# A change to a kernel

A Trainium2 kernel in Tile. Each change is traced through the code before it is run; then its result is given, and at the end why.

## The inputs

From the reference program:

~~~python
D_MODEL = 1024
BATCH = 1
SEQ = 256
DEPTH = 2
GRID_W = 64
CTX_LEN = 256
EPS = 1e-6
N_BRANCH = 3
M_HEADS = 4
M_DH = 128
M_WIDTH = M_HEADS * M_DH
M_CHUNK = 128
M_CONV = 3
M_FGATE_BIAS_LO = 3.0
M_FGATE_BIAS_HI = 6.0
A_HEADS = 8
A_NOPE = 64
A_ROPE = 32
A_VDIM = 64
A_QRANK = 384
A_KVRANK = 256
A_WIDTH = A_HEADS * A_VDIM
ATT_SCALE = (A_NOPE + A_ROPE) ** -0.5
Q_BLOCK = 128
ROPE_THETA = 10000.0
G_GROUPS = 4
G_CHUNK = 128
G_WIDTH = 512
G_DG = G_WIDTH // G_GROUPS
N_GROUPS = 4
EXP_PER_GROUP = 4
N_EXPERTS = N_GROUPS * EXP_PER_GROUP
TOP_K = 2
D_EXPERT = 512
IN_SPLIT = (M_WIDTH, M_WIDTH, M_WIDTH, M_WIDTH, 4 * M_HEADS, A_QRANK, A_KVRANK, A_ROPE,
            G_WIDTH, G_WIDTH, D_MODEL, D_MODEL, D_MODEL)
D_IN = sum(IN_SPLIT)
kernel_name = 'hybrid_mlstm_mla_gmlp_hmoe_diffusion_block'
~~~

The reference program's inputs, by name, type and shape:

~~~text
x: float32 [1, 256, 1024]
c: float32 [1, 1024]
ctx: float32 [1, 256, 1024]
c_ctx: float32 [1024]
w_ada: float32 [2, 1024, 6144]
b_ada: float32 [2, 6144]
norm1: float32 [2, 1024]
norm2: float32 [2, 1024]
final_norm: float32 [1024]
w_in: float32 [2, 1024, 6832]
m_conv: float32 [2, 3, 1024]
m_gate_b: float32 [2, 16]
m_norm: float32 [2, 512]
a_qnorm: float32 [2, 384]
a_wuq: float32 [2, 384, 768]
a_kvnorm: float32 [2, 256]
a_wukv: float32 [2, 256, 1024]
g_ws: float32 [2, 4, 128, 128]
g_bs: float32 [2, 4, 128]
g_vnorm: float32 [2, 512]
w_pa: float32 [2, 512, 1024]
w_pb: float32 [2, 512, 1024]
w_pc: float32 [2, 512, 1024]
w_out: float32 [2, 1024, 1024]
r_group: float32 [2, 1024, 4]
r_group_b: float32 [2, 4]
r_expert: float32 [2, 1024, 16]
r_expert_b: float32 [2, 16]
e_w1: float32 [2, 16, 1024, 512]
e_w3: float32 [2, 16, 1024, 512]
e_w2: float32 [2, 16, 512, 1024]
~~~

## The kernel

This version passes the check below. Parts that the changes do not touch are left out, as marked.

~~~python
from contextlib import ExitStack
import numpy as np
import concourse.bass as bass
import concourse.tile as tile
from concourse import mybir
from concourse.bass import ds
from concourse.masks import make_identity
from concourse._compat import with_exitstack
F32 = mybir.dt.float32
F32R = mybir.dt.float32r
BF16 = mybir.dt.bfloat16
I32 = mybir.dt.int32
AF = mybir.ActivationFunctionType
ALU = mybir.AluOpType
AX = mybir.AxisListType
PSUM = bass.MemoryType.PSUM
DRAM = bass.MemoryType.DRAM
P = 128
D = 1024
KT = 8
TC = 256
T = 512
EPS = 1e-6
NE = 16
DE = 512
NH = 4
AH = 8
ASC = 96 ** -0.5
BIG = float(2 ** 20)
SEGS = ((0, 0, TC), (1, TC, T))
C_BADA, C_N1, C_N2, C_CONV, C_QN, C_KVN, C_MN, C_GVN, C_MGB, C_FN, NVEC = 0, 48, 56, 64, 88, 91, 93, 97, 101, 102, 110
O_MQ, O_MK, O_MV, O_MO, O_MG, O_AQ, O_AKV, O_AKR, O_GU, O_GV, O_BRA, O_BRB, O_BRC = (
    0, 512, 1024, 1536, 2048, 2064, 2448, 2704, 2736, 3248, 3760, 4784, 5808)
PRE0 = 20
HMIX = 3
POOL0 = 0
DVEPT = 1
AHEAD0 = 0
LATE = 2
LATER = 16
TAIL = 4
START1 = 8
WHO0 = "00010011"
WHO1 = "00100000"
POST0 = 20
PRE1 = 18
FIRST0 = ["b2"]*4+["a"]*4
RING0 = ["h"]*8+["w"]*2+["wa"]*2
FIRST1 = []
RING1 = ["h","h","h","h","w","wa","a","a","a"]
YSPLIT = 32
PK = 2
START0 = 18
WHO = "1212101210121222"
TAGS = dict(a=9, w=2, wa=2, wh=2, wl=2, h=8, t2=4, e1=2, e2=2, cz=2, b2=6, ad=1)
SMALL = dict(r8=2, rt=2, gkr=1, mx=4, ars=4, ge=2, dn=2, oh=9, A=2, eq=2, eqm=2, tb=2)
class Ctx:
    def t(self, shape, dt, tag, name=None):
        return self.sb.tile(shape, dt, name=name or tag, tag=tag, bufs=TAGS[tag])
    def s(self, shape, dt, tag, name=None):
        return self.sp.tile(shape, dt, name=name or tag, tag=tag, bufs=SMALL.get(tag, 1))
    def mm(self):
        return self.pm.tile([P, 512], F32, name="mm", tag="mm")
    def bank(self, shape, name):
        return self.ps.tile(shape, F32, name=name, tag="sm")
def preload(g, after, func):
    with g.tc.issue_after(after.ins):
        g.nc.scalar.preload_act_table(func)
def mm3(nc, ps, lh, ll, rh, rl, first, last):
    nc.tensor.matmul(ps, lh, rh, start=first, stop=False)
    nc.tensor.matmul(ps, lh, rl, start=False, stop=False)
    return nc.tensor.matmul(ps, ll, rh, start=False, stop=last)
ROWS = dict(a=4, b2=1, cz=1, t2=1, e2=1)
def unit_rows(tag):
    return ROWS.get(tag, 2)
def split_from(g, hi, lo, src, eng=None):
    g.nc.scalar.activation(hi, src, AF.Copy)
    (eng or g.nc.vector).tensor_tensor(lo, src, hi.bitcast(F32), op=ALU.subtract)
class Pipe:
    def __init__(self, g, tags, look, hl_tags):
        self.g, self.tags, self.look, self.hl_tags = g, tags, look, hl_tags
        self.units, self.items, self.raws, self.ready = [], [], [], []
        self.pos = self.hl_i = self.pool = self.ahead = 0
    def add(self, key, parts, kt, nk, kind=""):
        tag = self.tags(len(self.units))
        nk = min(unit_rows(tag), nk)
        u = len(self.units)
        self.units.append((tag, [p[kt * P:(kt + nk) * P] for p in parts], nk))
        step = 2 if kind != "raw" else nk
        for o in range(0, nk, step):
            self.items.append((key, kt + o, min(step, nk - o), u, o, kind))
        return nk
    def add_matrix(self, key, parts, K, kind=""):
        kt = 0
        while kt < K:
            kt += self.add(key, parts, kt, K - kt, kind)
    def load(self, n):
        g = self.g
        while len(self.raws) < min(n, len(self.units)):
            tag, parts, nk = self.units[len(self.raws)]
            raw = g.t([P, unit_rows(tag), 512], F32, tag, "wraw")
            off = 0
            for src in parts:
                w = src.shape[-1]
                g.nc.sync.dma_start(raw[:, 0:nk, off:off + w], src.rearrange("(k p) f -> p k f", p=P))
                off += w
            self.raws.append((raw, off))
    def fill(self, n):
        g = self.g
        while len(self.ready) < min(n, len(self.items)):
            _, _, nk, u, o, kind = self.items[len(self.ready)]
            self.load(u + 1 + self.ahead)
            raw, w = self.raws[u]
            if kind == "raw":
                self.ready.append(raw)
                continue
            if self.hl_tags[self.hl_i % len(self.hl_tags)] == "a":
                t = g.t([P, 2, 2, 512], F32R, "a", "whl")
                hi, lo = t[:, 0], t[:, 1]
            else:
                hi, lo = g.t([P, 2, 512], F32R, "wh", "whi"), g.t([P, 2, 512], F32R, "wl", "wlo")
            self.hl_i += 1
            if kind == "kv":
                for kk in range(nk):
                    split_from(g, hi[:, kk, :].rearrange("p (s h c) -> p h s c", s=2, c=64),
                               lo[:, kk, :].rearrange("p (s h c) -> p h s c", s=2, c=64),
                               raw[:, o + kk, :].rearrange("p (h s c) -> p h s c", s=2, c=64))
            else:
                eng = g.nc.gpsimd if self.pool and self.hl_i % self.pool == 0 else None
                split_from(g, hi[:, 0:nk, 0:w], lo[:, 0:nk, 0:w], raw[:, o:o + nk, 0:w], eng)
            self.ready.append((hi, lo))
    def peek(self):
        return self.items[self.pos][0]
    def next(self, key):
        self.fill(self.pos + 1 + self.look)
        k, kt, nk = self.items[self.pos][0:3]
        assert k == key, (k, key)
        r = self.ready[self.pos]
        self.ready[self.pos] = None
        self.pos += 1
        return kt, nk, r
    def matrix(self, key, K):
        kt = 0
        while kt < K:
            k0, nk, r = self.next(key)
            assert k0 == kt
            yield kt, nk, r
            kt += nk
            if self.g.ticking:
                tick(self.g)
            early(self.g)
def sweep(nk, n, last):
    return [(kk, c) for c in range(n) for kk in range(nk)] if last else [(kk, c) for kk in range(nk) for c in range(n)]
def fm_group(g, key, K, nch, rhs, ncols, evac):
    ps = [g.mm() for _ in range(nch)]
    for kt, nk, (hi, lo) in g.pipe.matrix(key, K):
        for kk, c in sweep(nk, nch, kt + nk == K):
            k = kt + kk
            rh, rl = rhs(k, c)
            cs = slice(c * P, (c + 1) * P)
            mm3(g.nc, ps[c][:, 0:ncols[c]], hi[:, kk, cs], lo[:, kk, cs], rh, rl, k == 0, k == K - 1)
    for c in range(nch):
        evac(c, ps[c][:, 0:ncols[c]])
def tm_group(g, key, K, tiles, lhs, evac):
    ps = [g.mm() for _ in tiles]
    for kt, nk, (hi, lo) in g.pipe.matrix(key, K):
        for kk, i in sweep(nk, len(tiles), kt + nk == K):
            k = kt + kk
            lh, ll = lhs(k, tiles[i])
            mm3(g.nc, ps[i], lh, ll, hi[:, kk, :], lo[:, kk, :], k == 0, k == K - 1)
    for i, t in enumerate(tiles):
        evac(t, ps[i])
def ada_load(g, l, gi, tag):
    n = 1 if tag == "a" else 2
    res = []
    for kp in range(n):
        raw = g.t([P, KT // n, 256], F32, tag, "adw")
        kr = D // n
        g.nc.sync.dma_start(raw, g.w_ada[l][kp * kr:(kp + 1) * kr, gi * 256:(gi + 1) * 256].rearrange("(k p) f -> p k f", p=P))
        res += [raw[:, kk, :] for kk in range(KT // n)]
    return res
class Ada:
    def __init__(self, g, l, pieces):
        self.g, self.l, self.pieces, self.n = g, l, pieces, 0
    def step(self, raws=None):
# ... lines 186 to 192 left out
        for k in range(KT):
            r = 32 * (k % 4)
            nc.tensor.matmul(self.ps[r:r + 32, :], g.sc62[:, k, 30 - 2 * j:62 - 2 * j], raws[k],
                             start=(j == 0 and k < 4), stop=(j == n - 1 and k >= 4))
        self.n += 1
        if self.n < n:
# ... lines 199 to 205 left out
        while i < n:
            m = i
            while m + 1 < n and self.pieces[m + 1] == self.pieces[m] + 1:
                m += 1
            a, b = 2 * self.pieces[i], 2 * self.pieces[m] + 2
# ... lines 211 to 215 left out
def tick(g, n=1):
    for _ in range(n):
        if g.pending:
            b = g.pending[0]
            b.step()
            if b.n == len(b.pieces):
                g.pending.pop(0)
def early(g):
    if g.first:
        g.first.pop(0)()
def norm_sums(g, xcols, width, dve_busy=False):
# ... lines 227 to 229 left out
    for i in range(n):
        sq = g.t([P, 512], F32, "t2", "sq")
        if i % 2 == 0 or dve_busy:
            nc.scalar.activation(sq[:, 0:width], xcols[i], AF.Square)
# ... lines 234 to 238 left out
def norm_rstd(g, xcols, width, dim, ss=None, between=None):
# ... lines 240 to 242 left out
    ss = ss or norm_sums(g, xcols, width)
    sp = g.t([P, 512], F32, "t2", "sp")
    nc.vector.tensor_copy(sp[0:32 * ng, 0:width], ss[0:32 * ng, 0:width])
    pt = g.bank([P, 4], "sst")
# ... lines 247 to 254 left out
    for i in range(nt):
        nc.tensor.matmul(rr[:, i * P:(i + 1) * P], rs[:, i:i + 1].to_broadcast([P, P]), g.ident, start=True, stop=True)
    return rr, rs
def modulation(g, l, which, A):
    nc = g.nc
    sh, sc, nv = (0, 8, C_N1) if which == 1 else (24, 32, C_N2)
    def scale(k, n):
        nc.vector.scalar_tensor_tensor(A[:, k:k + n, :], g.ada[l][:, sc + k:sc + k + n, :], 1.0,
                                       g.vec[l][:, nv + k:nv + k + n, None].to_broadcast([P, n, 2]), op0=ALU.add, op1=ALU.mult)
    return A, lambda k, s: g.ada[l][:, sh + k, s:s + 1], scale
def norm_mixer(g, l, between=None):
    nc = g.nc
    rr, _ = norm_rstd(g, [g.xT[:, k, :] for k in range(KT)], T, D, g.ss, between)
    g.ss = None
    A, B, scale = modulation(g, l, 1, g.s([P, KT, 2], F32, "A"))
    def chunk(k):
        if k % 2 == 0:
            scale(k, 2)
        u = g.t([P, 512], F32, "t2", "u")
        if l and k % HMIX:
            nc.vector.tensor_tensor(u, g.xT[:, k, :], rr, op=ALU.mult)
            for s, a, b in SEGS:
# ... lines 277 to 285 left out
def h_cols(g, k, a, b):
    return g.h[k][:, 0, a:b], g.h[k][:, 1, a:b]
R_LO, R_HI = slice(64, 96), slice(96, 128)
def rotate(g, dst, src):
    nc = g.nc
    t1 = g.s([P, 256], F32, "rt")
    nc.vector.tensor_tensor(t1[R_LO, :], src[R_LO, :], g.rope[R_LO, 0, :], op=ALU.mult)
    t2 = g.s([P, 256], F32, "rt")
    nc.vector.tensor_tensor(t2[R_LO, :], src[R_HI, :], g.rope[R_HI, 1, :], op=ALU.mult)
    nc.vector.tensor_tensor(dst, t1[R_LO, :], t2[R_LO, :], op=ALU.add)
def attention_proj(g, l):
    nc = g.nc
# ... lines 298 to 302 left out
    def ev1(c, ps):
        if c < 3:
            nc.scalar.activation(aqr[:, c, 0:wq], ps, AF.Copy)
        else:
            nc.vector.tensor_copy(g.gkr, ps)
# ... lines 308 to 312 left out
    def normed(raw, rr, n, width, col):
        if n * width <= 1024:
            hl = g.t([P, 2, n, width], F32R, "a", "nhl")
            hi, lo = hl[:, 0], hl[:, 1]
        else:
            hi, lo = [g.t([P, n, width], F32R, "a", "nhl") for _ in range(2)]
        for c in range(n):
            u = g.t([P, 512], F32, "t2", "u")
            nc.vector.scalar_tensor_tensor(u[:, 0:width], raw[:, c, 0:width], g.vec[l][:, col + c:col + c + 1],
                                           rr[:, 0:width], op0=ALU.mult, op1=ALU.mult)
            split_from(g, hi[:, c, 0:width], lo[:, c, 0:width], u[:, 0:width])
        return hi, lo
    rr, _ = norm_rstd(g, [aqr[:, c, 0:wq] for c in range(3)], wq, 384)
    qh, ql = normed(aqr, rr, 3, wq, C_QN)
    rr, _ = norm_rstd(g, [akr[:, c, :] for c in range(2)], T, 256)
# ... lines 328 to 337 left out
    def uq(gi):
        def evq(c, ps):
            dst = qT(gi * 4 + c)
            lc = TC - q0
            if lc:
                nc.scalar.activation(dst[0:96, 0:lc], ps[0:96, 0:lc], AF.Copy)
            nc.scalar.activation(dst[0:64, lc:wq], ps[0:64, lc:wq], AF.Copy)
            rotate(g, dst[R_LO, lc:wq], ps[:, lc:wq])
        fm_group(g, ("uq", gi), 3, 4,
                 lambda k, c: (qh[:, k, 0:wq], ql[:, k, 0:wq]), [wq] * 4, evq)
# ... lines 348 to 351 left out
        _, _, (hi, lo) = g.pipe.next(("ukv", gi))
# ... lines 353 to 368 left out
    for kt in kt_:
        nc.gpsimd.tensor_copy(kt[R_LO, :, :], g.gkr[R_LO, None, :].to_broadcast([32, 4, 512]))
    if l == 0:
        nc.vector.memset(qt_[1][0:1, 0, 0:1], 0.0)
    yb = g.t([P, 4, 512], F32, "a", "yb")
    for gi in range(2):
# ... lines 375 to 379 left out
def attention(g, l, hp, qT, kT, va, yb):
# ... lines 381 to 383 left out
    for qt in range(q0, 4):
# ... lines 385 to 388 left out
        for h in (2 * hp, 2 * hp + 1):
# ... lines 390 to 402 left out
            for j in range(nk):
                nc.tensor.transpose(pt[:, j, :], pr[:, j * P:(j + 1) * P], g.ident)
            pts.append(g.t([P, 4, P], F32, "e2", "pts"))
            if h % 2 and DVEPT:
                nc.vector.tensor_copy(pts[-1][:, 0:nk, :], pt[:, 0:nk, :])
            else:
# ... lines 409 to 416 left out
def mlstm_gates(g, l):
# ... lines 418 to 422 left out
    for j in range(4):
        nc.tensor.matmul(gT[:, j, 0, :], gr[:, j * P:(j + 1) * P], g.ident[0:16, 0:8], start=True, stop=True)
        t = perm[j]
        nc.tensor.matmul(gT[:, j, 1, :], gr[:, t * P:(t + 1) * P], g.ident[0:16, 8:16], start=True, stop=True)
    gS = g.s([P, 4, 2, 8], F32, "gS")
    nc.vector.tensor_copy(gS, gT)
    e = g.s([P, 4, 2, 4], F32, "ge", "ge1")
    last = nc.scalar.activation(e, gS[:, :, :, 4:8], AF.Abs)
    with g.tc.issue_after(last.ins):
        nc.scalar.preload_act_table_set("natural_log_exp_and_others")
    e2 = g.s([P, 4, 2, 4], F32, "ge", "ge2")
    nc.scalar.activation(e2, e, AF.Exp, scale=-1.0)
    e3 = g.s([P, 4, 2, 4], F32, "ge", "ge3")
    nc.scalar.activation(e3, e2, AF.Ln, bias=1.0)
    lf = g.s([P, 4, 2, 4], F32, "lf")
    nc.vector.scalar_tensor_tensor(lf.rearrange("p a b c -> p (a b) c"),
# ... lines 439 to 452 left out
    for j in range(4):
        nc.tensor.matmul(pa[0:8, j, :], az[:, 0, j, :], g.ident, start=True, stop=False)
        nc.tensor.matmul(pa[0:8, j, :], az[:, 1, j, :], g.anti, start=False, stop=True)
    pe = g.bank([P, 4], "pe")
# ... lines 457 to 460 left out
    be = g.s([8, 4], F32, "be")
# ... lines 462 to 468 left out
    dg = g.s([8, 2, 4, 8], F32, "dg")
    i8 = g.ident[0:8, None, 0:8].to_broadcast([8, 4, 8])
    nc.vector.tensor_tensor(dg[:, 0], i8, mp[:, 0:4, None].to_broadcast([8, 4, 8]), op=ALU.mult)
    nc.vector.tensor_tensor(dg[:, 1], i8, Mr[:, :, P - 1:P].to_broadcast([8, 4, 8]), op=ALU.mult)
# ... lines 473 to 477 left out
    for j in range(4):
        nc.tensor.matmul(pM[:, j].rearrange("p b c -> p (b c)"), Mr[:, j, :], g.ident[0:8, 0:8], start=True, stop=True)
    Mt = g.s([P, 4, 2, 4], F32, "Mt")
    nc.vector.tensor_copy(Mt, pM)
    pM2 = g.bank([P, 4, 4], "pM2")
    nc.tensor.matmul(pM2, g.anti, Mt[:, :, 1, :], start=True, stop=True)
    M = g.s([P, 4, 2, 4], F32, "M")
# ... lines 485 to 487 left out
    for j in range(4):
        nc.tensor.matmul(pR[0:8, j, :], M[:, j].rearrange("p b c -> p (b c)"), g.ident, start=True, stop=True)
    nM = g.s([8, 4, P], F32, "r8", "nM")
    nc.vector.tensor_scalar(nM, pR[0:8], -1.0, None, op0=ALU.mult)
# ... lines 492 to 504 left out
    def evac(c, ps):
        col = C_CONV + which * 4 + c
        wt = lambda tap: g.vec[l][:, col + 8 * tap:col + 8 * tap + 1]
        z = y[:, c, lo_t:T]
        nc.scalar.activation(z, ps, AF.Copy, scale=wt(1))
        for s, x0, x1 in segs:
            x0, x1 = x0 - lo_t, x1 - lo_t
            nc.vector.scalar_tensor_tensor(z[:, x0 + 1:x1], ps[:, x0:x1 - 1], wt(0), z[:, x0 + 1:x1], op0=ALU.mult, op1=ALU.add)
            nc.vector.scalar_tensor_tensor(z[:, x0:x1 - 1], ps[:, x0 + 1:x1], wt(2), z[:, x0:x1 - 1], op0=ALU.mult, op1=ALU.add)
# ... lines 514 to 536 left out
        pt = g.bank([P, 4, P], "pt")
# ... lines 538 to 541 left out
def mlstm(g, l, gates, qc, kc, ktok, v1):
# ... lines 543 to 546 left out
    ST = {}
# ... lines 548 to 550 left out
    for j in range(4):
        for d in range(2):
# ... lines 553 to 570 left out
            if need_out:
# ... lines 572 to 582 left out
                W = g.t([P, NH, P], F32, "e1", "W")
                for h in range(NH):
                    last = nc.scalar.activation(W[:, h, :], pw[:, h, :], AF.Exp, bias=a_[:, j, d, h:h + 1])
                PT = g.t([P, NH, P], F32, "e1", "PT")
# ... lines 587 to 616 left out
def out_tiles(l):
    return range(4) if l == 0 else range(2, 4)
# ... lines 619 to 621 left out
    tiles = out_tiles(l)
# ... lines 623 to 633 left out
def group_squares(g, ms, src, tiles):
    nc = g.nc
    for t in tiles:
        sq = g.t([P, 4, P], F32, "t2", "sqg")
        v = src(t)
        nc.vector.tensor_tensor(sq, v, v, op=ALU.mult)
        nc.vector.tensor_reduce(ms[:, t, :], sq, axis=AX.X, op=ALU.add)
def gmlp(g, l, gv, gu, ms, after):
    nc = g.nc
    tiles = out_tiles(l)
# ... lines 644 to 653 left out
    sl = ms[:, :, tiles[0]:, :]
    with g.tc.issue_after(last.ins):
        last = nc.scalar.activation(sl, sl, AF.Sqrt, scale=1.0 / P, bias=g.eps)
    nc.vector.reciprocal(sl, sl)
    ms = ms[:, 0]
    yc = g.t([P, 4, 512], F32, "a", "yc")
    for t in tiles:
# ... lines 661 to 663 left out
        for c in range(4):
            nc.tensor.matmul(ps[:, c, :], v[:, c, :], gws[:, c, :], start=True, stop=True)
        y = g.t([P, 4, P], F32, "t2", "yg")
        ts_ = slice(t * P, (t + 1) * P)
        for c in range(4):
# ... lines 669 to 671 left out
def mlstm_out(g, l, hs, smo, ms, after):
    nc = g.nc
    tiles = out_tiles(l)
    with g.tc.issue_after(after.ins):
        nc.scalar.activation(smo[:, tiles[0]:, :], smo[:, tiles[0]:, :], AF.Sigmoid)
    ya = g.t([P, 4, 512], F32, "a", "ya")
    for t in tiles:
        y = g.t([P, NH, P], F32, "t2", "ym")
        nc.vector.tensor_tensor(y, hs[:, t], ms[:, t, :, None].to_broadcast([P, NH, P]), op=ALU.mult)
        nc.vector.tensor_tensor(y, y, smo[:, t, :].rearrange("p (h c) -> p h c", c=P), op=ALU.mult)
        pt = g.bank([P, 4, P], "pt")
        for c in range(4):
            nc.tensor.transpose(pt[:, c, :], y[:, c, :], g.ident)
        for c in range(4):
            nc.scalar.activation(ya[:, c, t * P:(t + 1) * P], pt[:, c, :], AF.Copy, scale=g.vec[l][:, C_MN + c:C_MN + c + 1])
    return ya
def hi_lo(g, wd, name):
    if wd == T:
        return [g.t([P, 4, T], F32R, "a", name) for _ in range(2)]
    t = g.t([P, 2, 4, wd], F32R, "a", name)
    return t[:, 0], t[:, 1]
def branch(g, l, off, yx, y, mode, yHL=None):
# ... lines 694 to 699 left out
    for half in range(2):
        sg = [None] * 4
        def ev(c, ps, half=half):
            sg[c] = g.t([P, 512], F32, "b2", "sg")
            last = nc.scalar.activation(sg[c][:, 0:wd], ps, AF.Sigmoid)
            if mode == 2 and half == 1 and c == 3:
                preload(g, last, AF.Sqrt)
        o = off + half * 512
        fm_group(g, ("br", o), KT, 4, lambda k, c: h_cols(g, k, lo_t, T), [wd] * 4, ev)
        def ev2(c, ps, half=half):
            dst = y[half][:, c, 0:wd]
            if mode == 0:
                nc.vector.tensor_tensor(dst, ps, sg[c][:, 0:wd], op=ALU.mult)
            else:
                t = g.t([P, 512], F32, "cz", "bt")
                nc.vector.tensor_tensor(t[:, 0:wd], ps, sg[c][:, 0:wd], op=ALU.mult)
                if mode == 1:
                    nc.vector.tensor_tensor(dst, dst, t[:, 0:wd], op=ALU.add)
                else:
                    nc.vector.tensor_tensor(t[:, 0:wd], dst, t[:, 0:wd], op=ALU.add)
                    split_from(g, yHL[half][0][:, c, 0:wd], yHL[half][1][:, c, 0:wd], t[:, 0:wd])
# ... lines 721 to 740 left out
def mixer(g, l):
# ... lines 742 to 764 left out
        def modulate(i):
            b = Ada(g, 0, (i, 4 + i))
            for gi in b.pieces:
                b.step(raws[gi])
        chunk = norm_mixer(g, l, lambda: modulate(0))
        def pair(i):
            if i:
                modulate(i)
            chunk(2 * i)
            chunk(2 * i + 1)
# ... lines 775 to 806 left out
    if l == 0:
        z = g.t([P, 512], F32, "cz", "zeros")
        nc.gpsimd.memset(z, 0.0)
        for i in range(4):
            nc.gpsimd.dma_start(g.fsum[i * P:(i + 1) * P, :].rearrange("p (q f) -> p q f", q=2), z[:, None, :].to_broadcast([P, 2, 512]))
    lo_t = 0 if l == 0 else TC
    wd = T - lo_t
    segs = [s for s in SEGS if s[1] >= lo_t]
    for half in range(2):
        def ev(c, ps, half=half):
            j = half * 4 + c
            for s, x0, x1 in segs:
                nc.vector.scalar_tensor_tensor(g.xT[:, j, x0:x1], ps[:, x0 - lo_t:x1 - lo_t], g.ada[l][:, 16 + j, s:s + 1],
                                               g.xT[:, j, x0:x1], op0=ALU.mult, op1=ALU.add)
# ... lines 821 to 825 left out
def first_argmax(g, o, v, vmax, shape, tag):
    nc = g.nc
    n = len(shape) - 2
    e = g.s([P, 4] + shape[2:], F32, tag)[:, 0:shape[1]]
    w4 = g.w4[:, None, :] if n == 1 else g.w4[:, None, None, :]
    nc.vector.tensor_tensor(e, v, vmax.to_broadcast(shape), op=ALU.is_equal)
    nc.vector.tensor_tensor(e, e, w4.to_broadcast(shape), op=ALU.mult)
    m = g.s([P, 4] + shape[2:-1] + [1], F32, tag + "m")[:, 0:shape[1]]
    nc.vector.tensor_reduce(m, e, axis=AX.X, op=ALU.max)
    nc.vector.tensor_tensor(o, e, m.to_broadcast(shape), op=ALU.is_equal)
def router_prep(g, l):
    nc = g.nc
    segs = SEGS if l == 0 else SEGS[1:]
    rw = g.t([P, KT, 32], F32, "b2", "rw")
    nc.gpsimd.dma_start(rw, g.rw_d[l])
    A, B, scale = modulation(g, l, 2, g.cp.tile([P, KT, 2], F32, name="A2", tag="A2"))
    scale(0, KT)
    rwa = g.t([P, 2, KT, 32], F32, "b2", "rwa")
    for s, _, _ in segs:
        nc.vector.tensor_tensor(rwa[:, s], rw, A[:, :, s:s + 1].to_broadcast([P, KT, 32]), op=ALU.mult)
# ... lines 846 to 849 left out
    evB = g.cp.tile([P, 2], F32, name="evB", tag="evB")
# ... lines 851 to 854 left out
    cb = g.cp.tile([P, 2, 32], F32, name="cb", tag="cb")
    nc.vector.tensor_tensor(cb, pcB, g.rb[l][:, None, :].to_broadcast([P, 2, 32]), op=ALU.add)
    return A, B, rwa, cb
def route(g, l):
# ... lines 859 to 864 left out
    if l == 0:
        r.xg = [g.t([P, 2, D], F32, "a", "xg") for _ in range(2)]
        for t in r.xg:
            nc.gpsimd.memset(t, 0.0)
    A, B, rwa, cb = g.router
    x0 = segs[0][1]
# ... lines 871 to 873 left out
    for s, a, b in segs:
        for k in range(KT):
            q = 32 * (k % 4)
            nc.tensor.matmul(pl[q:q + 32, a - x0:b - x0], rwa[:, s, k, :], g.xT[:, k, a:b], start=(k < 4), stop=(k >= 4))
    le = g.t([P, 512], F32, "t2", "le")
    nc.scalar.activation(le[:, 0:Tm], pl[:, 0:Tm], AF.Copy)
    plt = g.mm()[:, 0:128].rearrange("p (a b) -> p a b", b=32)
# ... lines 881 to 887 left out
    for k in range(0, KT, 2):
        us = []
        for c in range(2):
            u = g.t([P, 512], F32, "t2", "u")
            us.append(u)
            nc.vector.tensor_tensor(u[:, 0:Tm], g.xT[:, k + c, x0:T], rr[:, 0:Tm], op=ALU.mult)
            for s, a, b in segs:
                o = slice(a - x0, b - x0)
                m = int(WHO[2 * (k + c) + s])
                if m == 1:
                    nc.gpsimd.tensor_scalar(u[:, o], u[:, o], A[:, k + c, s:s + 1], B(k + c, s), op0=ALU.mult, op1=ALU.add)
                elif m == 2:
                    nc.vector.tensor_scalar(u[:, o], u[:, o], A[:, k + c, s:s + 1], B(k + c, s), op0=ALU.mult, op1=ALU.add)
# ... lines 901 to 903 left out
        for j in range(nt // 2):
            pt = g.bank([P, 2, 2, P], "pt")
            for i in range(2):
                for c in range(2):
                    t = 2 * j + i
                    nc.tensor.transpose(pt[:, i, c, :], us[c][:, t * P:(t + 1) * P], g.ident)
            h = r.tok[:, :, f] if l else g.t([P, 2, 256], F32, "b2", "htok")
            nc.scalar.activation(h, pt.rearrange("p i c f -> p i (c f)"), AF.Copy)
            if l == 0:
# ... lines 913 to 926 left out
    first_argmax(g, sel, gl, gm, s4, "gq")
    e2 = sm4("e2r", 4, 4)
    nc.vector.scalar_tensor_tensor(e2, o[0], -3.0e38, el, op0=ALU.mult, op1=ALU.add)
    v2 = sm4("v2m", 4, 1)
    nc.vector.tensor_reduce(v2, e2, axis=AX.X, op=ALU.max)
    first_argmax(g, o[1], e2, v2, s44, "eq")
    r.Ek = Ek = sm("Ek", [P, 2, 4, 4, 4])
    for k in range(2):
        nc.vector.tensor_tensor(Ek[:, k, 0:nt], o[k], sel[:, :, :, None].to_broadcast(s44), op=ALU.mult)
    E = sm("E", [P, 4, 16])
# ... lines 937 to 941 left out
    for i in range(nt + 1):
        for i2 in range(i):
            nc.tensor.matmul(pr[:, i, :], g.onesb, Eb[:, i2, :], start=(i2 == 0), stop=(i == nt and i2 == i - 1))
        if i < nt:
            nc.tensor.matmul(pr[:, i, :], g.slt, Eb[:, i, :], start=(i == 0), stop=True)
    r.rp = rp = sm("rp", [P, 4, 16])
    nc.vector.scalar_tensor_tensor(rp[:, 0:nt], pr[:, 0:nt], 1.0, E[:, 0:nt], op0=ALU.add, op1=ALU.mult)
    def weights():
        r.rk = rk = sm("rk", [P, 5, 16])
        nc.vector.tensor_copy(rk[:, 0:nt + 1], pr[:, 0:nt + 1])
        mc = sm("mc", [P, 1])
        nc.vector.tensor_reduce(mc, rk[:, nt, :], axis=AX.X, op=ALU.max)
        r.mci = g.s([P, 1], I32, "mci")
        nc.vector.tensor_copy(r.mci, mc)
        gd = sm4("gd", 5)
        nc.vector.tensor_tensor(gd[:, :, 0:4], gl, gm.to_broadcast(s4), op=ALU.subtract)
        d = sm4("d21", 4)
        nc.vector.tensor_tensor(d, v2.rearrange("p t a b -> p t (a b)"), v1.rearrange("p t a b -> p t (a b)"), op=ALU.subtract)
        nc.vector.tensor_tensor(d, d, sel, op=ALU.mult)
        nc.vector.tensor_reduce(gd[:, :, 4:5], d, axis=AX.X, op=ALU.add)
        ge = sm4("gexp", 5)
        preload(g, nc.scalar.activation(ge, gd, AF.Exp), AF.Silu)
        gs = sm4("gs", 1)
        nc.vector.tensor_reduce(gs, ge[:, :, 0:4], axis=AX.X, op=ALU.add)
        s2 = sm4("s2", 1)
        nc.vector.tensor_scalar(s2, ge[:, :, 4:5], 1.0, None, op0=ALU.add)
        nc.vector.tensor_tensor(s2, s2, gs, op=ALU.mult)
        r.pw = pw = sm4("pw", 2)
        nc.vector.reciprocal(pw[:, :, 0:1], s2)
        nc.vector.tensor_tensor(pw[:, :, 1:2], pw[:, :, 0:1], ge[:, :, 4:5], op=ALU.mult)
        r.wE = sm4("wE", 16)
        w2 = sm4("wE2", 16)
        for k, dst in ((0, r.wE), (1, w2)):
            nc.vector.tensor_tensor(dst, Ek[:, k, 0:nt].rearrange("p t a b -> p t (a b)"), pw[:, :, k:k + 1].to_broadcast([P, nt, 16]), op=ALU.mult)
        nc.vector.tensor_tensor(r.wE, r.wE, w2, op=ALU.add)
    r.weights = weights
    return r
def overflow_tokens(g, r, i, x):
    nc = g.nc
    for q in range(2):
        if r.tok is None:
            row = g.s([P, 512], F32, "ow")
            nc.sync.dma_start(row, g.h2d[i * P:(i + 1) * P, q * 512:(q + 1) * 512])
        else:
            row = r.tok[:, i, q * 512:(q + 1) * 512]
        pt = g.bank([P, 4, P], "pt")
        for c in range(4):
            nc.tensor.transpose(pt[:, c, :], row[:, c * P:(c + 1) * P], g.ident)
        nc.scalar.activation(x[q], pt, AF.Copy)
def overflow_expert(g, l, x, e, put):
    nc = g.nc
    def product(ps, lhs, wsrc, K, cols):
        for k in range(K):
            raw = g.s([P, 512], F32, "ow")
            nc.sync.dma_start(raw, wsrc[l, ds(e, 1), k * P:(k + 1) * P, cols].rearrange("o p f -> p (o f)"))
            nc.tensor.matmul(ps, lhs(k), raw, start=(k == 0), stop=(k == K - 1))
    ph = []
    for wsrc in (g.e_w1, g.e_w3):
        ph.append(g.mm())
        product(ph[-1], lambda k: x[k // 4][:, k % 4, :], wsrc, KT, slice(0, DE))
    s = g.t([P, 512], F32, "cz", "os")
    nc.scalar.activation(s, ph[0], AF.Silu)
    nc.vector.tensor_tensor(s, s, ph[1], op=ALU.mult)
    pt = g.bank([P, 4, P], "pt")
    for c in range(4):
        nc.tensor.transpose(pt[:, c, :], s[:, c * P:(c + 1) * P], g.ident)
    gt = g.t([P, 4, P], F32, "cz", "ogt")
    nc.scalar.activation(gt, pt, AF.Copy)
    for q in range(2):
        py = g.mm()
        product(py, lambda k: gt[:, k, :], g.e_w2, 4, slice(q * 512, (q + 1) * 512))
        put(q, py)
def overflow(g, l, r, cap, put_tile):
    nc = g.nc
    nt = r.nt
    wt = g.s([P, 4, 16], F32, "ovw")
    nc.vector.tensor_scalar(wt[:, 0:nt], r.rk[:, 0:nt], float(cap) - 0.5, None, op0=ALU.is_gt)
    nc.vector.tensor_tensor(wt[:, 0:nt], wt[:, 0:nt], r.wE, op=ALU.mult)
    x = [g.t([P, 4, P], F32, "e2", "ox") for _ in range(2)]
    acc = [g.t([P, 512], F32, "b2", "acc") for _ in range(2)]
    for i in range(nt):
        overflow_tokens(g, r, i, x)
        for a in acc:
            nc.vector.memset(a, 0.0)
        with g.tc.For_i(0, NE) as e:
            def put(q, py):
                nc.vector.scalar_tensor_tensor(acc[q], py, wt[:, i, ds(e, 1)], acc[q], op0=ALU.mult, op1=ALU.add)
            overflow_expert(g, l, x, e, put)
        put_tile(i, acc)
def w2_view(g, l, e, q):
    return g.e_w2[l, e][:, q * 512:(q + 1) * 512]
def moe_rows(g, r, st, cap=P):
    nc = g.nc
    nt = r.nt
    n_tok = nt * P
    idx = g.s([P, 16, 1], I32, "idx")
    sw = g.s([P, 16], F32, "sw")
    wp = g.s([P, 4, 16, 3], BF16, "wp")
    late = {}
    def slots(e):
        ohs = []
        pt = g.mm()[:, 0:2]
        for i in range(nt):
            oh = g.s([P, P], BF16, "oh")
            ohs.append(oh)
            nc.vector.tensor_scalar(oh, g.iota, r.rp[:, i, e:e + 1], None, op0=ALU.is_equal)
            nc.tensor.matmul(pt, oh, g.pln[:, i, :], start=(i == 0), stop=(i == nt - 1))
        tb = g.s([P, 2], F32, "tb")
        nc.vector.tensor_copy(tb, pt)
        nc.vector.scalar_tensor_tensor(idx[:, e, :], tb[:, 0:1], BIG + 256.0, tb[:, 1:2], op0=ALU.add, op1=ALU.add)
        if e >= NE - LATE:
            tok = g.s([P, 1], F32, "tok")
            nc.vector.scalar_tensor_tensor(tok, tb[:, 0:1], BIG + 256.0, tb[:, 1:2], op0=ALU.add, op1=ALU.add)
            late[e] = [None, g.t([P, 512], F32R, "e2", "C")]
            iota = g.t([P, 512], F32, "t2", "tokens")
            nc.gpsimd.iota(iota, [[1, 512]], base=0, channel_multiplier=0, allow_small_or_imprecise_dtypes=True)
            nc.vector.tensor_scalar(late[e][1], iota, tok, None, op0=ALU.is_equal)
        return ohs
    def slot_weights(e, ohs):
        pt = g.mm()[:, 0:3]
        for i in range(nt):
            nc.tensor.matmul(pt, ohs[i], wp[:, i, e, :], start=(i == 0), stop=(i == nt - 1))
        nc.vector.tensor_reduce(sw[:, e:e + 1], pt, axis=AX.X, op=ALU.add)
    def weight_planes():
        rest = g.s([P, 4, 16], F32, "rest")
        nc.vector.tensor_copy(wp[:, :, :, 0], r.wE)
        nc.vector.tensor_tensor(rest, r.wE, wp[:, :, :, 0], op=ALU.subtract)
        nc.vector.tensor_copy(wp[:, :, :, 1], rest)
        nc.vector.tensor_tensor(wp[:, :, :, 2], rest, wp[:, :, :, 1], op=ALU.subtract)
    xg = r.xg
    def gather(e):
        nc.gpsimd.indirect_dma_start(out=xg[(e // 2) % 2][:, e % 2, :], out_offset=None, in_=g.h2d,
                                     in_offset=bass.IndirectOffsetOnAxis(ap=idx[:, e, 0:1], axis=0),
                                     bounds_check=n_tok - 1, oob_is_err=False)
    def prep(e):
        x = g.t([P, 2, KT, P], F32R, "a", "x")
        for q in range(2):
            pt = g.bank([P, 4, P], "pt")
            for c in range(4):
                k = q * 4 + c
                nc.tensor.transpose(pt[:, c, :], xg[(e // 2) % 2][:, e % 2, k * P:(k + 1) * P], g.ident)
            split_from(g, x[:, 0, q * 4:q * 4 + 4, :], x[:, 1, q * 4:q * 4 + 4, :], pt)
        return x
    def second(e, G):
        pt = g.bank([P, 4, P], "pt")
        for c in range(4):
            nc.tensor.transpose(pt[:, c, :], G[:, c * P:(c + 1) * P], g.ident)
        split = [y_split(e, q) for q in range(2)]
        if not all(split):
            gt = g.t([P, 4, P], F32, "e2", "gt")
            nc.scalar.activation(gt, pt, AF.Copy)
        if any(split):
            gh, gl = [g.t([P, 4, P], F32R, "cz", "gtr") for _ in range(2)]
            split_from(g, gh, gl, pt)
        ysb = g.t([P, 2, D], F32R, "a", "yhl") if e in late else g.t([P, D], F32, "a", "ysb")
        for q in range(2):
            py = g.bank([P, 512], "py")
            for kt, nk, raw in st.matrix(("y", e, q), 4):
                for kk in range(nk):
                    k = kt + kk
                    if split[q]:
                        last = mm3(nc, py, gh[:, k, :], gl[:, k, :], raw[0][:, kk, :], raw[1][:, kk, :], k == 0, k == 3)
                    else:
                        last = nc.tensor.matmul(py, gt[:, k, :], raw[:, kk, :], start=(k == 0), stop=(k == 3))
            f = slice(q * 512, (q + 1) * 512)
            if e not in late:
                nc.scalar.activation(ysb[:, f], py, AF.Copy, scale=sw[:, e:e + 1])
                continue
            nc.scalar.activation(ysb[:, 0, f], py, AF.Copy, scale=sw[:, e:e + 1])
            nc.vector.scalar_tensor_tensor(ysb[:, 1, f], py, sw[:, e:e + 1], ysb[:, 0, f].bitcast(F32), op0=ALU.mult, op1=ALU.subtract)
            late[e][0] = ysb
        if e not in late:
            nc.gpsimd.indirect_dma_start(out=g.fsum, out_offset=bass.IndirectOffsetOnAxis(ap=idx[:, e, 0:1], axis=0),
                                         in_=ysb, in_offset=None, bounds_check=n_tok - 1, oob_is_err=False, compute_op=ALU.add)
        return last
    def load_sums():
        res = [g.t([P, 2, D], F32, "a", "frow") for _ in range(2)]
        for i in range(nt):
            nc.gpsimd.dma_start(res[i // 2][:, i % 2, :], g.fsum[i * P:(i + 1) * P, :])
        return res
    def add_sums(k):
        pt = g.bank([P, nt, P], "pt")
        for i in range(nt):
            nc.tensor.transpose(pt[:, i, :], fs[i // 2][:, i % 2, k * P:(k + 1) * P], g.ident)
        to_x(k, pt.rearrange("p i c -> p (i c)"), WHO0[k] == "1")
    def total(k, e, ps):
        y, C = late[e]
        for part in range(2):
            nc.tensor.matmul(ps, y[:, part, k * P:(k + 1) * P], C, start=(e == NE - LATE and part == 0), stop=(e == NE - 1 and part == 1))
    def to_x(k, ps, by_pool):
        t = g.t([P, 512], F32, "t2", "gated") if by_pool else None
        for s, a, b in SEGS:
            x = g.xT[:, k, a:b]
            if by_pool:
                nc.scalar.activation(t[:, a:b], ps[:, a:b], AF.Copy, scale=g.ada[0][:, 40 + k, s:s + 1])
            else:
                nc.vector.scalar_tensor_tensor(x, ps[:, a:b], g.ada[0][:, 40 + k, s:s + 1], x, op0=ALU.mult, op1=ALU.add)
        if by_pool:
            nc.gpsimd.tensor_tensor(g.xT[:, k, :], g.xT[:, k, :], t, op=ALU.add)
    ohs = {}
    for e in range(2):
        ohs[e] = slots(e)
        gather(e)
    xs = {0: prep(0)}
    r.weights()
    weight_planes()
    for e in range(4):
# ... lines 1149 to 1154 left out
    for e in range(NE):
        if e + 3 < NE:
            gather(e + 3)
        if e + 1 < NE:
            xs[e + 1] = prep(e + 1)
        if e + 4 < NE:
            slot_weights(e + 4, slots(e + 4))
        x = xs.pop(e)
        ph = [g.mm() for _ in range(2)]
        at = [0, 0]
# ... lines 1165 to 1167 left out
            for kk in range(nk):
                k = k0 + kk
                mm3(nc, ph[w], x[:, 0, k, :], x[:, 1, k, :], hi[:, kk, :], lo[:, kk, :], k == 0, k == KT - 1)
            at[w] += nk
        G = g.t([P, 512], F32, "e1", "G")
        last = nc.scalar.activation(G, ph[0], AF.Silu)
        if e == NE - 1:
            preload(g, last, AF.Sqrt)
        nc.vector.tensor_tensor(G, G, ph[1], op=ALU.mult)
        if e == 1:
            cnt = nc.values_load(r.mci[0:1, 0:1], min_val=0, max_val=T)
            with g.tc.If(cnt > cap):
                def put(i, acc):
                    for q in range(2):
                        nc.sync.dma_start(g.fsum[i * P:(i + 1) * P, q * 512:(q + 1) * 512], acc[q])
                overflow(g, 0, r, cap, put)
        if pend is not None:
            last = second(*pend)
            if e == NE - LATE:
                fs = load_sums()
        pend = (e, G)
    ps = {k: g.mm() for k in range(4)}
    for k in range(4):
        total(k, NE - 2, ps[k])
    second(*pend)
    with g.tc.issue_after(last.ins):
        for k in range(KT):
            add_sums(k)
    for k in range(KT):
        if k >= 4:
            ps[k] = g.bank([P, 512], "tot")
            total(k, NE - 2, ps[k])
        total(k, NE - 1, ps[k])
        to_x(k, ps[k], WHO1[k] == "1")
    g.ss = norm_sums(g, [g.xT[:, k, :] for k in range(KT)], T, True)
def moe_chip(g, r, st, cap=64):
    nc = g.nc
    nt = r.nt
    tok = r.tok
    facc = g.t([P, KT, 256], F32, "a", "facc")
    nc.gpsimd.memset(facc, 0.0)
    wE = r.wE
    cnt = nc.values_load(r.mci[0:1, 0:1], min_val=0, max_val=T)
    with g.tc.If(cnt > cap):
        def put(i, acc):
            for q in range(2):
                pt = g.bank([P, 4, P], "pt")
                for c in range(4):
                    nc.tensor.transpose(pt[:, c, :], acc[q][:, c * P:(c + 1) * P], g.ident)
                sl = facc[:, q * 4:q * 4 + 4, i * P:(i + 1) * P]
                nc.vector.tensor_tensor(sl, sl, pt, op=ALU.add)
        overflow(g, 1, r, cap, put)
    def prep(gi):
        oh = g.t([P, 2, 2, P], F32, "e1", "oh2")
        for i in range(nt):
            for s in range(2):
                e = 2 * gi + s
                cs = slice(s * cap, (s + 1) * cap)
                nc.vector.tensor_scalar(oh[:, 0, i, cs], g.iota[:, 0:cap], r.rp[:, i, e:e + 1], None, op0=ALU.is_equal)
                nc.vector.tensor_scalar(oh[:, 1, i, cs], g.iota[:, 0:cap], r.rp[:, i, e:e + 1], wE[:, i, e:e + 1], op0=ALU.is_equal, op1=ALU.mult)
        x = g.t([P, KT, P], F32, "wh", "x1")
        for q in range(2):
            pt = g.bank([P, 4, P], "pt")
            for c in range(4):
                k = q * 4 + c
                for i in range(nt):
                    nc.tensor.matmul(pt[:, c, :], tok[:, i, k * P:(k + 1) * P], oh[:, 0, i, :], start=(i == 0), stop=(i == nt - 1))
            if q == 0:
                nc.scalar.activation(x[:, 0:4, :], pt, AF.Copy)
            else:
                nc.vector.tensor_copy(x[:, 4:8, :], pt)
        return x, oh
    def weights(oh):
        pc = g.bank([P, 2, P], "pcw")
        for i in range(nt):
            nc.tensor.transpose(pc[:, i, :], oh[:, 1, i, :], g.ident)
        cw = g.t([P, 2, P], F32, "e2", "cw")
        nc.vector.tensor_copy(cw, pc)
        return cw
    def second(gi, G, cw):
        pt = g.bank([P, 4, P], "pt")
        for c in range(4):
            nc.tensor.transpose(pt[:, c, :], G[:, c * P:(c + 1) * P], g.ident)
        gt = g.t([P, 4, P], F32, "b2", "gt")
        nc.scalar.activation(gt, pt, AF.Copy)
        ysb = g.t([P, D], F32, "wl", "ysb")
        for q in range(2):
            py = g.bank([P, 512], "py")
            for kt, nk, raws in paired(st, ("y", gi, q), 4):
                for kk in range(nk):
                    k = kt + kk
                    for s in range(2):
                        hs = slice(s * cap, (s + 1) * cap)
                        nc.tensor.matmul(py[hs, :], gt[:, k, hs], raws[s][:, kk, :], start=(k == 0), stop=(k == 3))
            nc.scalar.activation(ysb[:, q * 512:(q + 1) * 512], py, AF.Copy)
        for q in range(4):
            pf = g.bank([P, 2, 256], "pf")
            for c in range(2):
                k = q * 2 + c
                nc.tensor.matmul(pf[:, c, :], ysb[:, k * P:(k + 1) * P], cw.rearrange("p a b -> p (a b)"), start=True, stop=True)
            nc.vector.tensor_tensor(facc[:, q * 2:q * 2 + 2, :], facc[:, q * 2:q * 2 + 2, :], pf, op=ALU.add)
    xs = {0: prep(0)}
    pend = None
    n = NE // 2
    for gi in range(n):
        x, oh = xs.pop(gi)
        ph = [g.mm() for _ in range(2)]
        for w in range(2):
            for kt, nk, raws in paired(st, ("h", gi, w), KT):
                if w and kt == PK:
                    cw = weights(oh)
                    if gi + 1 < n:
                        xs[gi + 1] = prep(gi + 1)
                for kk in range(nk):
                    k = kt + kk
                    for s in range(2):
                        hs = slice(s * cap, (s + 1) * cap)
                        nc.tensor.matmul(ph[w][hs, :], x[:, k, hs], raws[s][:, kk, :], start=(k == 0), stop=(k == KT - 1))
        G = g.t([P, 512], F32, "cz", "G")
        last = nc.scalar.activation(G, ph[0], AF.Silu)
        if gi == n - 1:
            preload(g, last, AF.Sqrt)
        nc.vector.tensor_tensor(G, G, ph[1], op=ALU.mult)
        if pend is not None:
            second(*pend)
        pend = (gi, G, cw)
    second(*pend)
    return facc
def paired(st, key, K):
    kt = 0
    while kt < K:
        a = st.next(key + (0,))
        b = st.next(key + (1,))
        assert a[0:2] == b[0:2] and a[0] == kt
        yield kt, a[1], (a[2], b[2])
        kt += a[1]
def y_split(e, q):
    i = 2 * e + q
    return (i + 1) * YSPLIT // 32 > i * YSPLIT // 32
def stream_rows(g):
    n0 = len(FIRST0)
    st = Pipe(g, lambda i: FIRST0[i] if i < n0 else RING0[(i - n0) % len(RING0)], 3, ["w", "a"])
    st.pool, st.ahead = POOL0, AHEAD0
    def ys(e):
        for q in range(2):
            st.add_matrix(("y", e, q), [w2_view(g, 0, e, q)], 4, "" if y_split(e, q) else "raw")
    for e in range(NE):
        at = [0, 0]
        while min(at) < KT:
            w = 0 if at[0] <= at[1] else 1
            at[w] += st.add(("h", e, w), [(g.e_w1, g.e_w3)[w][0, e]], at[w], KT - at[w])
        if e:
            ys(e - 1)
    ys(NE - 1)
    return st
def stream_pairs(g):
    n0 = len(FIRST1)
    st = Pipe(g, lambda i: FIRST1[i // 2] if i < 2 * n0 else RING1[(i // 2 - n0) % len(RING1)], 0, [])
    def add(key, srcs, K):
        kt = 0
        while kt < K:
            for s in range(2):
                nk = st.add(key + (s,), [srcs[s]], kt, K - kt, "raw")
            kt += nk
    def ys(gi):
        for q in range(2):
            add(("y", gi, q), [w2_view(g, 1, 2 * gi + s, q) for s in range(2)], 4)
    for gi in range(NE // 2):
# ... lines 1336 to 1342 left out
def block_kernel(ctx, tc, x_t, c_t, vecs, w_ada, w_in, w_gk, w_uq2, a_wukv, gws, gbs, w_pa, w_pb, w_pc, w_out,
# ... lines 1344 to 1352 left out
    g.cp = cp = ctx.enter_context(tc.tile_pool(name="cp", bufs=1))
    g.sb = ctx.enter_context(tc.tile_pool(name="sb", bufs=1))
    g.pm = ctx.enter_context(tc.tile_pool(name="pm", bufs=4, space=PSUM))
    g.ps = ctx.enter_context(tc.tile_pool(name="ps", bufs=4, space=PSUM))
    dp = ctx.enter_context(tc.tile_pool(name="dp", bufs=1, space=DRAM))
# ... lines 1358 to 1360 left out
    def const(name, shape, src=None, dt=F32, eng=None):
        t = cp.tile(shape, dt, name=name, tag=name)
        if src is not None:
            (eng or nc.scalar).dma_start(t, src)
        return t
    cs = const("cs", [P, KT, 2], c_t, eng=nc.sync)
    g.sc62 = const("sc62", [P, KT, 62])
    nc.vector.memset(g.sc62, 0.0)
# ... lines 1369 to 1373 left out
    g.lsel = const("lsel", [P, 32], lsel)
    g.ident = const("ident", [P, P])
    make_identity(nc, g.ident)
    g.ones = const("ones", [P, P])
    nc.gpsimd.memset(g.ones, 1.0)
    g.eps = const("eps", [P, 1])
    nc.gpsimd.memset(g.eps, EPS)
    g.triF = const("triF", [P, P])
    nc.gpsimd.affine_select(g.triF, g.ones, [[1, P]], ALU.is_ge, 0.0, base=0, channel_multiplier=-1)
    g.triB = const("triB", [P, P])
    nc.gpsimd.affine_select(g.triB, g.ones, [[-1, P]], ALU.is_ge, 0.0, base=0, channel_multiplier=1)
    g.anti = const("anti", [P, P])
    nc.gpsimd.affine_select(g.anti, g.ones, [[1, P]], ALU.is_equal, 0.0, base=-(P - 1), channel_multiplier=1)
    g.identb = const("identb", [P, P], dt=BF16)
    nc.vector.tensor_copy(g.identb, g.ident)
    g.onesb = const("onesb", [P, P], dt=BF16)
    nc.vector.tensor_copy(g.onesb, g.ones)
    slt = g.t([P, 512], F32, "t2", "sltf")[:, 0:P]
    nc.vector.tensor_tensor(slt, g.triF, g.ident, op=ALU.subtract)
    g.slt = const("slt", [P, P], dt=BF16)
    nc.vector.tensor_copy(g.slt, slt)
    io = g.t([P, 512], F32, "t2", "iotaf")[:, 0:P]
    nc.gpsimd.iota(io, [[1, P]], base=1, channel_multiplier=0, allow_small_or_imprecise_dtypes=True)
    g.iota = const("iota", [P, P], dt=BF16)
    nc.vector.tensor_copy(g.iota, io)
    g.w4 = const("w4", [P, 4])
    nc.gpsimd.iota(g.w4, [[-1, 4]], base=4, channel_multiplier=0, allow_small_or_imprecise_dtypes=True)
    g.rope = const("rope", [P, 2, 256])
    nc.gpsimd.dma_start(g.rope[64:128], rope)
    g.mask = [const(f"mask{d}", [P, P], dt=BF16) for d in range(2)]
    for m, tri in zip(g.mask, (g.triF, g.triB)):
        nc.vector.tensor_scalar(m, tri, -1.0, 1.0e30, op0=ALU.add, op1=ALU.mult)
    io = const("tokens", [P, 4])
    nc.gpsimd.iota(io, [[P, 4]], base=-256, channel_multiplier=1, allow_small_or_imprecise_dtypes=True)
    g.pln = const("pln", [P, 4, 2], dt=BF16)
    nc.vector.memset(g.pln[:, :, 1:2], -BIG)
    nc.vector.tensor_copy(g.pln[:, :, 0:1], io[:, :, None])
    g.rb = [const(f"rb{l}", [P, 32], rb[l:l + 1, :].to_broadcast([P, 32]), eng=nc.gpsimd) for l in range(2)]
    g.ada = [const(f"ada{l}", [P, 48, 2]) for l in range(2)]
    g.h2d = dp.tile([512, D], F32, name="h2d", tag="h2d")
    g.fsum = dp.tile([512, D], F32, name="fsum", tag="fsum")
    g.pending = [Ada(g, l, range(a, b)) for l, a, b in ((0, 8, 16), (0, 16, 24), (1, 0, 8), (1, 8, LATER))]
    with tc.tile_pool(name="mx0", bufs=1) as g.sp:
# ... lines 1417 to 1419 left out
    with tc.tile_pool(name="moe0", bufs=1) as g.sp:
# ... lines 1421 to 1424 left out
    with tc.tile_pool(name="mx1", bufs=1) as g.sp:
# ... lines 1426 to 1428 left out
    with tc.tile_pool(name="moe1", bufs=1) as g.sp:
        r = route(g, 1)
        r.weights()
        facc = moe_chip(g, r, st)
        for k in range(KT):
            x = g.xT[:, k, TC:T]
            nc.vector.scalar_tensor_tensor(x, facc[:, k, :], g.ada[1][:, 40 + k, 1:2], x, op0=ALU.mult, op1=ALU.add)
        rr, _ = norm_rstd(g, [g.xT[:, k, TC:T] for k in range(KT)], TC, D)
        o = g.t([P, KT, 256], F32, "a", "o")
# ... lines 1438 to 1441 left out
def host_layout(inputs):
    f = lambda n: np.asarray(inputs[n])
    A = {}
# ... lines 1445 to 1490 left out
    cc = np.tile(np.arange(64, dtype=np.float32), rows)
# ... lines 1492 to 1504 left out
_OUT = (P, KT, 256)
def from_chip(o):
    return np.ascontiguousarray(np.asarray(o).transpose(2, 1, 0)).reshape(1, 256, D)
def kernel(**inputs):
# ... lines 1509 to 1512 left out
    for name, a in host_layout(inputs).items():
        arrays[f"in_{name}"] = a
        args.append(nc.dram_tensor(f"in_{name}", a.shape, mybir.dt.from_np(a.dtype), kind="ExternalInput").ap())
    args.append(nc.dram_tensor("out_0", _OUT, F32, kind="ExternalOutput").ap())
    with tile.TileContext(nc) as tc:
        block_kernel(tc, *args)
    r = _run(nc, [arrays], core_ids=[0])
    return from_chip(r.results[0]["out_0"])
~~~

## The check

Each version is built for the chip and then run in the instruction-level simulator with its race detector on. The run must end, and the outputs must be finite and agree with the reference within bounds. A version can fail by a data race, a semaphore race, a deadlock, NaN or inf, wrong values, a read of memory that it has not written, or a refusal by the build. The simulator fills memory that was never written with NaN and refuses most reads of bytes that still belong to an earlier tile. Tile gives a tile its slot at its first write; tiles of one tag take their slots in the order in which the code first writes them, while other ready work may be reordered; a deadlock over slots is found when the kernel is built.

## Change 1, to the kernel above

~~~diff
--- before.py
+++ after.py
@@ -33,7 +33,7 @@
     0, 512, 1024, 1536, 2048, 2064, 2448, 2704, 2736, 3248, 3760, 4784, 5808)
 PRE0 = 20
 HMIX = 3
-POOL0 = 0
+POOL0 = (5,7,10,13)
 DVEPT = 1
 AHEAD0 = 0
 LATE = 2
@@ -49,7 +49,6 @@
 FIRST1 = []
 RING1 = ["h","h","h","h","w","wa","a","a","a"]
 YSPLIT = 32
-PK = 2
 START0 = 18
 WHO = "1212101210121222"
 TAGS = dict(a=9, w=2, wa=2, wh=2, wl=2, h=8, t2=4, e1=2, e2=2, cz=2, b2=6, ad=1)
@@ -126,7 +125,7 @@
                                lo[:, kk, :].rearrange("p (s h c) -> p h s c", s=2, c=64),
                                raw[:, o + kk, :].rearrange("p (h s c) -> p h s c", s=2, c=64))
             else:
-                eng = g.nc.gpsimd if self.pool and self.hl_i % self.pool == 0 else None
+                eng = g.nc.gpsimd if self.pool and self.hl_i in self.pool else None
                 split_from(g, hi[:, 0:nk, 0:w], lo[:, 0:nk, 0:w], raw[:, o:o + nk, 0:w], eng)
             self.ready.append((hi, lo))
     def peek(self):
@@ -1207,16 +1206,6 @@
     facc = g.t([P, KT, 256], F32, "a", "facc")
     nc.gpsimd.memset(facc, 0.0)
     wE = r.wE
-    cnt = nc.values_load(r.mci[0:1, 0:1], min_val=0, max_val=T)
-    with g.tc.If(cnt > cap):
-        def put(i, acc):
-            for q in range(2):
-                pt = g.bank([P, 4, P], "pt")
-                for c in range(4):
-                    nc.tensor.transpose(pt[:, c, :], acc[q][:, c * P:(c + 1) * P], g.ident)
-                sl = facc[:, q * 4:q * 4 + 4, i * P:(i + 1) * P]
-                nc.vector.tensor_tensor(sl, sl, pt, op=ALU.add)
-        overflow(g, 1, r, cap, put)
     def prep(gi):
         oh = g.t([P, 2, 2, P], F32, "e1", "oh2")
         for i in range(nt):
@@ -1273,11 +1262,11 @@
         x, oh = xs.pop(gi)
         ph = [g.mm() for _ in range(2)]
         for w in range(2):
+            if w:
+                cw = weights(oh)
+                if gi + 1 < n:
+                    xs[gi + 1] = prep(gi + 1)
             for kt, nk, raws in paired(st, ("h", gi, w), KT):
-                if w and kt == PK:
-                    cw = weights(oh)
-                    if gi + 1 < n:
-                        xs[gi + 1] = prep(gi + 1)
                 for kk in range(nk):
                     k = kt + kk
                     for s in range(2):
@@ -1288,6 +1277,17 @@
         if gi == n - 1:
             preload(g, last, AF.Sqrt)
         nc.vector.tensor_tensor(G, G, ph[1], op=ALU.mult)
+        if gi == 1:
+            cnt = nc.values_load(r.mci[0:1, 0:1], min_val=0, max_val=T)
+            with g.tc.If(cnt > cap):
+                def put(i, acc):
+                    for q in range(2):
+                        pt = g.bank([P, 4, P], "pt")
+                        for c in range(4):
+                            nc.tensor.transpose(pt[:, c, :], acc[q][:, c * P:(c + 1) * P], g.ident)
+                        sl = facc[:, q * 4:q * 4 + 4, i * P:(i + 1) * P]
+                        nc.vector.tensor_tensor(sl, sl, pt, op=ALU.add)
+                overflow(g, 1, r, cap, put)
         if pend is not None:
             second(*pend)
         pend = (gi, G, cw)
~~~

### Trace

1. The hunks, in the diff's order.
 - `POOL0` goes from 0 to the tuple `(5,7,10,13)`. It reaches `st.pool` in `stream_rows` only.
 - `PK = 2` is deleted. Its only printed reader is `if w and kt == PK` in `moe_chip`.
 - `Pipe.fill` now tests `self.hl_i in self.pool`. This picks the engine that writes the `lo` half (tag "wl", or half of an "a" tile).
 - The count load, the `If`, `put` and `overflow(g, 1, ...)` are removed from before `prep` in `moe_chip`.
 - `weights(oh)` (tags "sm", "e2") and `prep(gi + 1)` (tags "e1", "wh", "sm") move ahead of the `w == 1` weight loop.
 - The count load and `If` reappear at `gi == 1`, after `G` is multiplied and before `second(*pend)`. The `If` body takes slots of tags "e2", "b2", "cz", "ow", "ovw", "mm", "sm", and adds to `facc`.

2. `POOL0` as a tuple. `Pipe.__init__` leaves `pool = 0`, and `0 and ...` short-circuits, so an untouched pipe never evaluates `in` on an int. For `stream_rows` the tuple is truthy. The old modulo test is gone, so no tuple is used as a divisor. `self.hl_i += 1` precedes the test, so values 5, 7, 10 and 13 mean the 5th, 7th, 10th and 13th converted items.
 Lists of two tags give index 4 "w" (separate "wh"/"wl" tiles), 6 "w", 9 "a" and 12 "w". Each tile is still written by one activation and one subtract.

3. Is the GpSimd subtract legal? It is `tensor_tensor(lo, src, hi.bitcast(F32), op=ALU.subtract)` with `src = raw[:, o:o + nk, 0:w]`. All three operands are `g.sb` tiles. The Trainium skill's PSUM page bars GpSimd from PSUM, and nothing here lies in PSUM. `hi` comes from ScalarE and the matmuls read `lo` later; both are tracked tile dependencies, so Tile places the waits. Widths and shapes equal those of the VectorE form. No fault is shown.

4. Deleted `PK`: the diff removes the reader together with the constant. No other printed line names it. Some of `stream_pairs` is left out, but its order of items does not depend on when `prep` is called. Closed.

5. Earlier `weights` and `prep`. At `gi = 0`, `w = 1`: `cw0` takes an "e2" slot, and `prep(1)` takes the second "e1" slot for `oh(1)` and the second "wh" slot for `x(1)`.
 At `gi = 1`: `cw1` takes the second "e2" slot. `prep(2)` needs an "e1" slot; `oh(0)` was last read by `weights(oh)` at `gi = 0`, so it frees. Its "wh" slot comes from `x(0)`, whose last matmul was in `gi = 0`.
 At `gi = 2`: `cw2` needs `cw0`'s slot, freed by `second(0)` at the end of `gi = 1`. In the last trip `gi + 1 < n` is false. `cw` is assigned in every trip before `pend` uses it. The move in itself holds up.

6. Removed block at the old place. `facc` is still zeroed by `nc.gpsimd.memset(facc, 0.0)` before any add. `r.mci` is written by `r.weights()`, called before `moe_chip`. The new `put` adds to `facc` with the same slices. Addition into `facc` can happen at any point, so the values do not depend on the place. Waits are made by Tile from tile accesses. No loss here.

7. The new place, looked at by slots. What is alive when `If` is reached at `gi = 1`?
 - `G0`: `G = g.t([P, 512], F32, "cz", "G")` from `gi = 0`, kept in `pend = (0, G0, cw0)`. Its last reader is `nc.tensor.transpose(pt[:, c, :], G[...], g.ident)` inside `second(0)`, which the code places after the `If`.
 - `G1`: just written by Silu and the multiply. Its last reader is in `second(1)`, called at `gi = 2`.
 - `cw0`, `cw1`: tag "e2". Their last readers are the `pf` matmuls of `second(0)` and `second(1)`.
 `TAGS` gives `e2=2` and `cz=2`, and `Ctx.t` passes `bufs=TAGS[tag]`. Both tags are full.

8. What does the `If` body want? `x = [g.t([P, 4, P], F32, "e2", "ox") for _ in range(2)]` asks for two "e2" slots, first written by `nc.scalar.activation(x[q], pt, AF.Copy)` in `overflow_tokens`. Inside the expert loop `s = g.t([P, 512], F32, "cz", "os")` and `gt = g.t([P, 4, P], F32, "cz", "ogt")` ask for two "cz" slots. So `ox[0]` needs `cw0` released, `ox[1]` needs `cw1` released, `os` needs `G0` released and `ogt` needs `G1` released.

9. Could the scheduler hoist `second(0)` and `second(1)` ahead of the `If`? An `If` is scheduled as one discrete unit, and nothing inside interleaves with outside work. The body therefore cannot pause after its first tiles while `second(0)` runs.
 Hoisting the whole of `second(0)` is blocked by tag order: its first tile is `pt = g.bank(...)`, tag "sm", and the body's own `g.bank` tiles ("sm") are written earlier in the code. `gt` in `second` is tag "b2", behind the body's two `acc` tiles. So `second(0)`'s transposes and `pf` matmuls come after the body's banks, and `cw0` and `G0` stay held until then. `second(1)` is further behind, its `pt` also being "sm".
 The cycle is: body waits for `cw0`; `cw0` waits for `second(0)`; `second(0)` waits for the body.

10. Is the runtime count a way out? `cnt > cap` being false would skip the body on the machine, but slots are assigned when the kernel is built, and the body is traced always. It does not help.

11. How did the earlier place avoid this? There `overflow` ran before any `cw` or `G` of `moe_chip` existed, so "e2" and "cz" carried no later reader. In `moe_rows`, the similar `If` at `e == 1` is followed by `second(0)`, but there `G` is tag "e1" and the "e2" tiles `C` come only from `e >= NE - LATE`; `YSPLIT = 32` makes `all(split)` true, so no "e2" `gt` exists. The "cz" pair `gtr` there is created inside `second`, after the body. That spot has free slots, whereas the moved one does not.

12. Other tags in the body: "b2" has 6 slots and `acc` takes 2. "mm" has 4, and `ph` of `gi = 1` is fully read by the multiply. "ow" is unshared by the loop. These would not have stopped it.

13. Weighing. The GpSimd subtract and the earlier `prep` raise nothing on the printed lines. The moved `If` requests two "e2" and two "cz" slots while `cw0`, `cw1`, `G0` and `G1` hold all four, with their last readers behind the body in code order. This does not depend on timing or data. The forecast is a slot deadlock found at the build, before any value is computed.

Verdict before the run: it deadlocks (chance of passing: 3 in 100).

### Result

The version deadlocked.

~~~text
DeadlockException: Deadlock detected!
Tile oh2_13928 (needed by I-13929, InstTensorScalarPtr from kernel.py::1215) is waiting for a slot of tag 'e1' of pool 'sb' (bufs=2); all of that tag's slots are held by oh2_13350, oh2_13776.
Tile ox_13433 (needed by I-13429, BassTileConditionalBlock from kernel.py::1282) is waiting for a slot of tag 'e2' of pool 'sb' (bufs=2); all of that tag's slots are held by cw_13276, cw_13348.
Tile wraw_13850 (needed by I-13851, InstDMACopy from kernel.py::104) is waiting for a slot of tag 'w' of pool 'sb' (bufs=2); all of that tag's slots are held by wraw_13698, wraw_13700.
Tile wraw_13858 (needed by I-13859, InstDMACopy from kernel.py::104) is waiting for a slot of tag 'wa' of pool 'sb' (bufs=2); all of that tag's slots are held by wraw_13706, wraw_13708.
Tile wraw_13870 (needed by I-13871, InstDMACopy from kernel.py::104) is waiting for a slot of tag 'a' of pool 'sb' (bufs=9); all of that tag's slots are held by facc_13223, ht_13102, wraw_13716, wraw_13718, wraw_13747, wraw_13749, wraw_13759, wraw_13761, wraw_13868.
Tile wraw_13958 (needed by I-13959, InstDMACopy from kernel.py::104) is waiting for a slot of tag 'h' of pool 'sb' (bufs=8); all of that tag's slots are held by wraw_13806, wraw_13808, wraw_13814, wraw_13816, wraw_13822, wraw_13824, wraw_13830, wraw_13832.
If the tiles on a line above must be live at the same time, raise bufs= for their tag or give some of them another tag.
  line 1517, in kernel: with tile.TileContext(nc) as tc:
~~~

## Why change 1 failed

Another version passed the same check. Against the failing version:

~~~diff
--- before.py
+++ after.py
@@ -1016,7 +1016,7 @@
     wt = g.s([P, 4, 16], F32, "ovw")
     nc.vector.tensor_scalar(wt[:, 0:nt], r.rk[:, 0:nt], float(cap) - 0.5, None, op0=ALU.is_gt)
     nc.vector.tensor_tensor(wt[:, 0:nt], wt[:, 0:nt], r.wE, op=ALU.mult)
-    x = [g.t([P, 4, P], F32, "e2", "ox") for _ in range(2)]
+    x = [g.t([P, 4, P], F32, "t2", "ox") for _ in range(2)]
     acc = [g.t([P, 512], F32, "b2", "acc") for _ in range(2)]
     for i in range(nt):
         overflow_tokens(g, r, i, x)
@@ -1272,7 +1272,7 @@
                     for s in range(2):
                         hs = slice(s * cap, (s + 1) * cap)
                         nc.tensor.matmul(ph[w][hs, :], x[:, k, hs], raws[s][:, kk, :], start=(k == 0), stop=(k == KT - 1))
-        G = g.t([P, 512], F32, "cz", "G")
+        G = g.t([P, 512], F32, "b2", "G")
         last = nc.scalar.activation(G, ph[0], AF.Silu)
         if gi == n - 1:
             preload(g, last, AF.Sqrt)
~~~

The message names the block itself: `ox_13433`, needed by a `BassTileConditionalBlock`, waits for tag 'e2' (`bufs=2`), whose slots `cw_13276` and `cw_13348` hold. The change moved `If(cnt > cap)` to `gi == 1`, after the `cw = weights(oh)` calls of `gi` 0 and 1 and before `second(*pend)`. `cw` is read by the `pf` matmuls of `second`; `second(0)` follows the block in the code and `second(1)` comes a trip later. The block is scheduled as one unit, so its `ox` pair must have slots that only later work frees. The 'e1', 'w', 'wa', 'a' and 'h' lines are likely the queue that piled up behind it.

`TAGS` also gives `cz=2`: `G` of `gi` 0 and 1 hold both while the body asks for `os` and `ogt`. The message does not list this second shortage.

Hunk 1 moves `ox` to 't2' (4 slots); hunk 2 moves `G` to 'b2' (6 slots), which leaves 'cz' to the body. In 'b2' the two `G` and two `acc` make four, besides `gt` of `second`. Both lines cure the slot conflict. Before the change the same `overflow` ran ahead of every `cw` and `G` of `moe_chip`. The two-slot tags come from the code; that an `If` is one unit is Tile's rule, and the message agrees with it by naming the block as the waiter.

On a chip. The build stops while the instructions are being ordered, so no program exists and nothing reaches a chip.

The trace in hindsight. The forecast was right. Steps 7 and 8 decided it: `cw0` and `cw1` fill 'e2', and the body asks for two more; the message prints the two holders and one waiting `ox`.

Step 12 says of "ow" that it "is unshared by the loop". That holds for the `gi` loop: no printed `moe_chip` tile outside the overflow uses the tag, while the `For_i` body inside the overflow does, by `raw = g.s([P, 512], F32, "ow")` in `product`.

The message settles the 'e2' half. The 'cz' half of step 8 is not listed, yet hunk 2 changes exactly that tag. The passing version has neither shortage. The `lo` subtract on GpSimd and the earlier `prep` remain in it and passed in the simulator.

To carry over. When a Tile `If` block is moved between the write of pending tiles and their last reader, count, for each tag used inside the block, the slots those pending tiles still hold, because the block needs its slots as one unit.
